# Causal bias for the MLA attention scores: its constant table, SBUF tile and setup, in a two-layer hybrid trunk kernel

A Trainium2 kernel in Tile, reviewed for correctness before it was run.

## The reference

~~~python
import jax, jax.numpy as jnp
from jax import lax
import numpy as np
D_MODEL = 1024
BATCH = 1
SEQ = 512
DEPTH = 2
MIX_WIDTH = D_MODEL
N_GROUPS = 4
GROUP_WIDTH = MIX_WIDTH // N_GROUPS
EPS = 1e-6
ROPE_THETA = 10000.0
MLA_HEADS = 4
MLA_NOPE = 64
MLA_ROPE = 32
MLA_V = GROUP_WIDTH // MLA_HEADS
MLA_Q_LORA = 256
MLA_KV_LORA = 128
ATTN_BLOCK = 128
SG_HEADS = 4
SG_CHUNK = 128
SG_HALF = GROUP_WIDTH
HG_HEADS = 4
HG_KEY = 128
HG_VAL = GROUP_WIDTH // HG_HEADS
HG_CHUNK = 64
RET_HEADS = 4
RET_QK = 64
RET_V = GROUP_WIDTH // RET_HEADS
RET_CHUNK = 128
D_FF = 2816
PLE_DIM = 256
IN_SPLITS = (MLA_Q_LORA, MLA_KV_LORA, MLA_ROPE,
             SG_HALF, SG_HALF,
             HG_HEADS * HG_KEY, HG_HEADS * HG_KEY, HG_HEADS * HG_VAL, HG_HEADS * HG_VAL,
             RET_HEADS * RET_QK, RET_HEADS * RET_QK, RET_HEADS * RET_V, RET_HEADS * RET_V)
IN_WIDTH = sum(IN_SPLITS)
kernel_name = 'hybrid_parallel_mla_sgu_hgrn2_retention_macaron'
def rmsnorm(x, g):
    xf = x.astype(jnp.float32)
    y = xf * lax.rsqrt(jnp.mean(xf * xf, axis=-1, keepdims=True) + EPS)
    return (y * g.astype(jnp.float32)).astype(x.dtype)
def layernorm(x, g):
    xf = x.astype(jnp.float32)
    xc = xf - jnp.mean(xf, axis=-1, keepdims=True)
    y = xc * lax.rsqrt(jnp.mean(xc * xc, axis=-1, keepdims=True) + EPS)
    return (y * g.astype(jnp.float32)).astype(x.dtype)
def swiglu(x, w_gate, w_up, w_down):
    return (jax.nn.silu(x @ w_gate) * (x @ w_up)) @ w_down
def rope(x, positions):
    d = x.shape[-1]
    inv = ROPE_THETA ** (-jnp.arange(0, d, 2, dtype=jnp.float32) / d)
    ang = positions.astype(jnp.float32)[..., None] * inv
    cos = jnp.cos(ang)[:, :, None, :]
    sin = jnp.sin(ang)[:, :, None, :]
    x1, x2 = jnp.split(x.astype(jnp.float32), 2, axis=-1)
    return jnp.concatenate([x1 * cos - x2 * sin, x1 * sin + x2 * cos], axis=-1).astype(x.dtype)
def mla_mixer(c_q, c_kv, k_pe, positions, q_norm, w_uq, kv_norm, w_ukv):
    B, S, _ = c_q.shape
    q = (rmsnorm(c_q, q_norm) @ w_uq).reshape(B, S, MLA_HEADS, MLA_NOPE + MLA_ROPE)
    q = jnp.concatenate([q[..., :MLA_NOPE], rope(q[..., MLA_NOPE:], positions)], axis=-1)
    kv = (rmsnorm(c_kv, kv_norm) @ w_ukv).reshape(B, S, MLA_HEADS, MLA_NOPE + MLA_V)
    k_rot = rope(k_pe[:, :, None, :], positions)
    k = jnp.concatenate([kv[..., :MLA_NOPE],
                         jnp.broadcast_to(k_rot, (B, S, MLA_HEADS, MLA_ROPE))], axis=-1)
    v = kv[..., MLA_NOPE:]
    scale = (MLA_NOPE + MLA_ROPE) ** -0.5
    nb = S // ATTN_BLOCK
    qb = (q * scale).reshape(B, nb, ATTN_BLOCK, MLA_HEADS, MLA_NOPE + MLA_ROPE).transpose(1, 0, 3, 2, 4)
    kh = k.transpose(0, 2, 1, 3)
    vh = v.transpose(0, 2, 1, 3)
    key_idx = jnp.arange(S)
    def query_block(args):
        q_blk, bi = args
        s = jnp.einsum('bhqd,bhkd->bhqk', q_blk, kh).astype(jnp.float32)
        q_idx = bi * ATTN_BLOCK + jnp.arange(ATTN_BLOCK)
        s = jnp.where(key_idx[None, :] <= q_idx[:, None], s, -jnp.inf)
        pr = jax.nn.softmax(s, axis=-1).astype(vh.dtype)
        return jnp.einsum('bhqk,bhkd->bhqd', pr, vh)
    o = lax.map(query_block, (qb, jnp.arange(nb)))
    return o.transpose(1, 0, 3, 2, 4).reshape(B, S, MLA_HEADS * MLA_V)
def spatial_gating_mixer(z_u, z_v, ln_g, w_s, b_s):
    B, S, _ = z_u.shape
    u = jax.nn.gelu(z_u, approximate=False)
    v = layernorm(jax.nn.gelu(z_v, approximate=False), ln_g)
    n = S // SG_CHUNK
    vh = v.reshape(B, n, SG_CHUNK, SG_HEADS, SG_HALF // SG_HEADS)
    causal = jnp.tril(jnp.ones((SG_CHUNK, SG_CHUNK), dtype=bool))
    w = jnp.where(causal[None], w_s, 0.0).astype(v.dtype)
    mixed = jnp.einsum('hts,bnshd->bnthd', w, vh) + b_s.T[None, None, :, :, None]
    return u * mixed.reshape(B, S, SG_HALF)
def hgrn2_mixer(q, f, i, g, lb, norm_g):
    B, S, _ = q.shape
    f32 = jnp.float32
    forget = lb + (1.0 - lb) * jax.nn.sigmoid(f.astype(f32))
    log_f = jnp.log(forget)
    k = 1.0 - forget
    n = S // HG_CHUNK
    def chunks(t, d):
        return t.astype(f32).reshape(B, n, HG_CHUNK, HG_HEADS, d).transpose(1, 0, 3, 2, 4)
    qc, kc, gc = chunks(q, HG_KEY), chunks(k, HG_KEY), chunks(log_f, HG_KEY)
    vc = chunks(i, HG_VAL)
    causal = jnp.tril(jnp.ones((HG_CHUNK, HG_CHUNK), dtype=bool))[None, None, :, :, None]
    def step(state, inp):
        qt, kt, vt, gt = inp
        b = jnp.cumsum(gt, axis=2)
        diff = jnp.where(causal, b[:, :, :, None, :] - b[:, :, None, :, :], -jnp.inf)
        scores = jnp.einsum('bhtk,bhtsk,bhsk->bhts', qt, jnp.exp(diff), kt)
        o = (jnp.einsum('bhts,bhsv->bhtv', scores, vt)
             + jnp.einsum('bhtk,bhkv->bhtv', qt * jnp.exp(b), state))
        b_last = b[:, :, -1:, :]
        new_state = (jnp.exp(b_last[:, :, 0, :])[..., None] * state
                     + jnp.einsum('bhsk,bhsv->bhkv', kt * jnp.exp(b_last - b), vt))
        return new_state, o
    state0 = jnp.zeros((B, HG_HEADS, HG_KEY, HG_VAL), f32)
    _, o = lax.scan(step, state0, (qc, kc, vc, gc))
    o = o.transpose(1, 0, 3, 2, 4).reshape(B, S, HG_HEADS, HG_VAL)
    o = o * lax.rsqrt(jnp.mean(o * o, axis=-1, keepdims=True) + EPS) * norm_g.astype(f32).reshape(HG_HEADS, HG_VAL)
    gate = jax.nn.silu(g.astype(f32)).reshape(B, S, HG_HEADS, HG_VAL)
    return (o * gate).reshape(B, S, HG_HEADS * HG_VAL).astype(q.dtype)
def retention_mixer(q, k, v, g, positions, norm_g):
    B, S, _ = q.shape
    f32 = jnp.float32
    H, C = RET_HEADS, RET_CHUNK
    n = S // C
    qr = rope(q.reshape(B, S, H, RET_QK), positions).astype(f32)
    kr = rope(k.reshape(B, S, H, RET_QK), positions).astype(f32) * (RET_QK ** -0.5)
    vr = v.reshape(B, S, H, RET_V).astype(f32)
    def chunks(t):
        return t.reshape(B, n, C, H, t.shape[-1]).transpose(0, 3, 1, 2, 4)
    qh, kh, vh = chunks(qr), chunks(kr), chunks(vr)
    lg = jnp.log1p(-jnp.power(2.0, -(5.0 + jnp.arange(H, dtype=f32))))
    pos = jnp.arange(C, dtype=f32)
    rel = pos[:, None] - pos[None, :]
    decay = jnp.where(rel >= 0, jnp.exp(jnp.maximum(rel, 0.0)[None] * lg[:, None, None]), 0.0)
    scores = jnp.einsum('bhntd,bhnsd->bhnts', qh, kh) * decay[None, :, None]
    o = jnp.einsum('bhnts,bhnse->bhnte', scores, vh)
    k_dec = kh * jnp.exp((C - 1.0 - pos)[None, :] * lg[:, None])[None, :, None, :, None]
    kv = jnp.einsum('bhnsd,bhnse->bhnde', k_dec, vh)
    cidx = jnp.arange(n, dtype=f32)
    gap = cidx[:, None] - 1.0 - cidx[None, :]
    cross = jnp.where(gap >= 0, jnp.exp(C * jnp.maximum(gap, 0.0)[None] * lg[:, None, None]), 0.0)
    state = jnp.einsum('hnm,bhmde->bhnde', cross, kv)
    q_dec = qh * jnp.exp((pos + 1.0)[None, :] * lg[:, None])[None, :, None, :, None]
    o = o + jnp.einsum('bhntd,bhnde->bhnte', q_dec, state)
    o = o.transpose(0, 2, 3, 1, 4).reshape(B, S, H, RET_V)
    oc = o - jnp.mean(o, axis=-1, keepdims=True)
    o = oc * lax.rsqrt(jnp.mean(oc * oc, axis=-1, keepdims=True) + EPS) * norm_g.astype(f32).reshape(H, RET_V)
    gate = jax.nn.silu(g.astype(f32)).reshape(B, S, H, RET_V)
    return (o * gate).reshape(B, S, H * RET_V).astype(q.dtype)
def setup_inputs(seed: int = 0) -> dict:
    key = jax.random.key(seed)
    ks = iter(jax.random.split(key, 40))
    f32 = jnp.float32
    def nrm(shape, scale):
        return jax.random.normal(next(ks), shape, f32) * scale
    def gain(shape):
        return 1.0 + 0.01 * jax.random.normal(next(ks), shape, f32)
    L, D = DEPTH, D_MODEL
    return {
        'x': nrm((BATCH, SEQ, D), 1.0),
        'p': nrm((DEPTH, BATCH, SEQ, PLE_DIM), 1.0),
        'positions': jnp.broadcast_to(jnp.arange(SEQ, dtype=jnp.int32), (BATCH, SEQ)),
        'ffn1_norm': gain((L, D)),
        'ffn1_w_gate': nrm((L, D, D_FF), D ** -0.5),
        'ffn1_w_up': nrm((L, D, D_FF), D ** -0.5),
        'ffn1_w_down': nrm((L, D_FF, D), D_FF ** -0.5),
        'mix_norm': gain((L, D)),
        'w_in': nrm((L, D, IN_WIDTH), D ** -0.5),
        'mla_q_norm': gain((L, MLA_Q_LORA)),
        'mla_w_uq': nrm((L, MLA_Q_LORA, MLA_HEADS * (MLA_NOPE + MLA_ROPE)), MLA_Q_LORA ** -0.5),
        'mla_kv_norm': gain((L, MLA_KV_LORA)),
        'mla_w_ukv': nrm((L, MLA_KV_LORA, MLA_HEADS * (MLA_NOPE + MLA_V)), MLA_KV_LORA ** -0.5),
        'sg_ln': gain((L, SG_HALF)),
        'sg_w_s': nrm((L, SG_HEADS, SG_CHUNK, SG_CHUNK), 0.5 * SG_CHUNK ** -0.5),
        'sg_b_s': 1.0 + nrm((L, SG_HEADS, SG_CHUNK), 0.1),
        'hg_lb_logits': nrm((L, HG_HEADS * HG_KEY), 1.0),
        'hg_norm': gain((L, HG_HEADS * HG_VAL)),
        'ret_norm': gain((L, RET_HEADS * RET_V)),
        'w_out': nrm((L, MIX_WIDTH, D), MIX_WIDTH ** -0.5),
        'ffn2_norm': gain((L, D)),
        'ffn2_w_gate': nrm((L, D, D_FF), D ** -0.5),
        'ffn2_w_up': nrm((L, D, D_FF), D ** -0.5),
        'ffn2_w_down': nrm((L, D_FF, D), D_FF ** -0.5),
        'ple_norm': gain((L, D)),
        'ple_w_proj': nrm((L, PLE_DIM, D), PLE_DIM ** -0.5),
        'ple_w_gate': nrm((L, D, D), D ** -0.5),
        'final_norm': gain((D,)),
    }
def reference(x, p, positions, ffn1_norm, ffn1_w_gate, ffn1_w_up, ffn1_w_down,
              mix_norm, w_in, mla_q_norm, mla_w_uq, mla_kv_norm, mla_w_ukv,
              sg_ln, sg_w_s, sg_b_s, hg_lb_logits, hg_norm, ret_norm, w_out,
              ffn2_norm, ffn2_w_gate, ffn2_w_up, ffn2_w_down,
              ple_norm, ple_w_proj, ple_w_gate, final_norm):
    split_points = np.cumsum(IN_SPLITS)[:-1].tolist()
    lb_all = jnp.cumsum(jax.nn.softmax(hg_lb_logits.astype(jnp.float32), axis=0), axis=0)
    lb_all = lb_all - lb_all[0:1]
    h = x
    for l in range(DEPTH):
        h = h + 0.5 * swiglu(rmsnorm(h, ffn1_norm[l]), ffn1_w_gate[l], ffn1_w_up[l], ffn1_w_down[l])
        z = rmsnorm(h, mix_norm[l]) @ w_in[l]
        (c_q, c_kv, k_pe, z_u, z_v, hq, hf, hi, hg,
         rq, rk, rv, rg) = jnp.split(z, split_points, axis=-1)
        y_a = mla_mixer(c_q, c_kv, k_pe, positions, mla_q_norm[l], mla_w_uq[l], mla_kv_norm[l], mla_w_ukv[l])
        y_b = spatial_gating_mixer(z_u, z_v, sg_ln[l], sg_w_s[l], sg_b_s[l])
        y_c = hgrn2_mixer(hq, hf, hi, hg, lb_all[l], hg_norm[l])
        y_d = retention_mixer(rq, rk, rv, rg, positions, ret_norm[l])
        h = h + jnp.concatenate([y_a, y_b, y_c, y_d], axis=-1) @ w_out[l]
        h = h + 0.5 * swiglu(rmsnorm(h, ffn2_norm[l]), ffn2_w_gate[l], ffn2_w_up[l], ffn2_w_down[l])
        gate = jax.nn.sigmoid(rmsnorm(h, ple_norm[l]) @ ple_w_gate[l])
        h = h + (p[l] @ ple_w_proj[l]) * gate
    return rmsnorm(h, final_norm)
_first_inputs = setup_inputs
def setup_inputs(seed=0):
    import zlib
    import numpy as np
    out = dict(_first_inputs(seed))
    spreads = {}
    factors = {'ffn1_norm': 8.0,
     'mix_norm': 4.967,
     'mla_q_norm': 8.0,
     'mla_kv_norm': 8.0,
     'sg_ln': 8.0,
     'hg_norm': 8.0,
     'ret_norm': 8.0,
     'ffn2_norm': 8.0,
     'ple_norm': 8.0,
     'final_norm': 5.601}
    for name, (base, spread) in spreads.items():
        noise = np.random.default_rng([zlib.crc32(name.encode()), seed]).standard_normal(out[name].shape)
        drawn = base * np.exp(spread * noise) if base else spread * noise
        out[name] = __import__('jax').numpy.asarray(drawn.astype(out[name].dtype))
    for name, factor in factors.items():
        out[name] = (out[name] * factor).astype(out[name].dtype)
    return out
_narrow_inputs = setup_inputs
def setup_inputs(seed=0):
    out = dict(_narrow_inputs(seed))
    wider = {'mla_q_norm': 3.6,
     'mla_kv_norm': 3.42,
     'sg_ln': 12.0,
     'sg_b_s': 5.27,
     'hg_norm': 6.34,
     'ret_norm': 6.73,
     'ffn2_norm': 3.96,
     'ple_norm': 12.0,
     'final_norm': 6.28}
    for name, times in wider.items():
        mean = out[name].mean()
        out[name] = (mean + times * (out[name] - mean)).astype(out[name].dtype)
    return out
_drawn_inputs = setup_inputs
def setup_inputs(seed=0):
    import zlib
    import numpy as np
    out = dict(_drawn_inputs(seed))
    spreads = {}
    factors = {}
    for name, (base, spread) in spreads.items():
        noise = np.random.default_rng([zlib.crc32(name.encode()), seed]).standard_normal(out[name].shape)
        drawn = base * np.exp(spread * noise) if base else spread * noise
        out[name] = __import__('jax').numpy.asarray(drawn.astype(out[name].dtype))
    for name, factor in factors.items():
        out[name] = (out[name] * factor).astype(out[name].dtype)
    return out
~~~

## The kernel before

This version gave wrong values:

~~~text
output 0 (1, 512, 1024): relative error 1.763e-01 (under 2e-2 is asked for); farthest at (0, 1, 519): 7.250190734863281 for 18.286540985107422
~~~

~~~python
import math
from contextlib import ExitStack
import numpy as np
import concourse.bass as bass
import concourse.tile as tile
from concourse import mybir
from concourse._compat import with_exitstack
F32 = mybir.dt.float32
F32R = mybir.dt.float32r
BF16 = mybir.dt.bfloat16
I32 = mybir.dt.int32
U8 = mybir.dt.uint8
AF = mybir.ActivationFunctionType
ALU = mybir.AluOpType
AX = mybir.AxisListType
P = 128
D = 1024
T = 512
L = 2
FF = 2816
KD = D // P
NF = FF // P
NFH = NF // 2
NB = T // P
PLE = 256
EPS = 1e-6
HS = 4
HV = 64
RET_QK = 64
RET_CHUNK = 128
MLA_SCALE = (64 + 32) ** -0.5
MAGIC = 12582912.0
TWO_PI = 2.0 * math.pi
C1 = 6.28125
C2 = float(np.float32(math.floor((TWO_PI - C1) * 2**20) / 2**20))
C3 = float(np.float32(TWO_PI - C1 - C2))
PI_LO = float(np.nextafter(np.float32(math.pi), np.float32(0.0)))
LN_MIN = 2.0**-60
V_FFN1, V_MIX, V_FFN2, V_PLE, V_FINAL = 0, 1, 2, 3, 8
NCOL = 9 * KD + L * 3 + L * 4
@with_exitstack
def trunk(ctx, tc, xT, pT, pos, wgu, wdn, winT, winN, wout, wpg, wpp, wmla,
          sgw, sgb, vecs, rows, cst, dec, msk, out):
    nc = tc.nc
    pe, act, dve, pool = nc.tensor, nc.scalar, nc.vector, nc.gpsimd
    cp = ctx.enter_context(tc.tile_pool(name="const", bufs=1))
    hp = ctx.enter_context(tc.tile_pool(name="resid", bufs=1))
    up = ctx.enter_context(tc.tile_pool(name="units", bufs=1))
    wp = ctx.enter_context(tc.tile_pool(name="weights", bufs=1))
    tp = ctx.enter_context(tc.tile_pool(name="temps", bufs=1))
    sp = ctx.enter_context(tc.tile_pool(name="small", bufs=1))
    pp = ctx.enter_context(tc.tile_pool(name="psum", bufs=1, space=bass.MemoryType.PSUM))
    uid = [0]
    def nm(s):
        uid[0] += 1
        return f"{s}{uid[0]}"
    def unit(dt=F32, shape=(P, 2, T), name="u"):
        return up.tile(list(shape), dt, tag="u", bufs=21, name=nm(name))
    def t2(shape=(P, T), dt=F32, name="t"):
        return tp.tile(list(shape), dt, tag="t", bufs=7, name=nm(name))
    def small(cols, name="s"):
        return sp.tile([P, cols], F32, tag="s", bufs=8, name=nm(name))
    def dense(name="d"):
        return pp.tile([P, T], F32, tag="d", bufs=4, name=nm(name))
    def mps(name="m"):
        return pp.tile([P, T], F32, tag="m", bufs=4, name=nm(name))
    h = [hp.tile([P, T], F32, name=f"h{k}") for k in range(KD)]
    vec = cp.tile([P, NCOL], F32, name="vec")
    nc.sync.dma_start(out=vec, in_=vecs)
    for k in range(KD):
        nc.sync.dma_start(out=h[k], in_=xT[:, k, :])
    cs = cp.tile([P, 7 + 2 * P], F32, name="cs")
    nc.scalar.dma_start(out=cs, in_=cst)
    ident = cs[:, 7:7 + P]
    caus = cs[:, 7 + P:7 + 2 * P]
    mk = cp.tile([P, 6, P], U8, name="mk")
    nc.scalar.dma_start(out=mk, in_=msk)
    eps = cp.tile([P, 1], F32, name="eps")
    pool.memset(eps, EPS)
    one1 = cp.tile([1, 1], F32, name="one1")
    pool.memset(one1, 1.0)
    ones = {}
    for n in (D, 256, 128):
        ones[n] = cp.tile([P, P], F32, name=f"ones{n}")
        pool.memset(ones[n], 1.0 / n)
    idb = cp.tile([P, P], BF16, name="idb")
    act.copy(idb, ident)
    negb = cp.tile([P, P], BF16, name="negb")
    def gain(i, k):
        return vec[:, i * KD + k:i * KD + k + 1]
    def weights(src, cols):
        raw = wp.tile([P, 2048], F32, tag="raw", bufs=2, name=nm("wr"))
        nc.sync.dma_start(out=raw[:, :cols], in_=src)
        hi = wp.tile([P, 2048], F32R, tag="whi", bufs=2, name=nm("wh"))
        lo = wp.tile([P, 2048], F32R, tag="wlo", bufs=2, name=nm("wl"))
        act.copy(hi[:, :cols], raw[:, :cols])
        dve.tensor_tensor(lo[:, :cols], raw[:, :cols], hi[:, :cols].bitcast(F32), op=ALU.subtract)
        return hi, lo
    def mm3(o, a, b, start, stop):
        pe.matmul(o, lhsT=a[0], rhs=b[0], start=start, stop=False)
        pe.matmul(o, lhsT=a[0], rhs=b[1], start=False, stop=False)
        pe.matmul(o, lhsT=a[1], rhs=b[0], start=False, stop=stop)
    def wpart(w, c0, n=P):
        return w[0][:, c0:c0 + n], w[1][:, c0:c0 + n]
    def xpart(x, c0=0, n=T):
        return x[:, 0, c0:c0 + n], x[:, 1, c0:c0 + n]
    def split(src, g=None, name="x"):
        x = unit(F32R, name=name)
        if g is None:
            act.copy(x[:, 0], src)
            dve.tensor_tensor(x[:, 1], src, x[:, 0].bitcast(F32), op=ALU.subtract)
        else:
            act.activation(x[:, 0], src, AF.Copy, scale=g)
            dve.scalar_tensor_tensor(x[:, 1], src, g, x[:, 0].bitcast(F32), op0=ALU.mult, op1=ALU.subtract)
        return x
    def rsqrt_refined(dst, src, scr):
        act.activation(dst, src, AF.Ln, bias=eps)
        act.activation(dst, dst, AF.Exp, scale=-0.5)
        dve.tensor_tensor(scr, dst, dst, op=ALU.mult)
        dve.scalar_tensor_tensor(scr, src, EPS, scr, op0=ALU.add, op1=ALU.mult)
        dve.tensor_scalar(scr, scr, -0.5, 1.5, op0=ALU.mult, op1=ALU.add)
        dve.tensor_tensor(dst, dst, scr, op=ALU.mult)
    def mean_rsqrt(acc, n, name):
        s = mps("ss")
        pe.matmul(s, lhsT=ones[n], rhs=acc, start=True, stop=True)
        r = tp.tile([P, T], F32, tag="r", bufs=3, name=nm(name))
        scr = t2()
        rsqrt_refined(r, s, scr)
        return r
    class Norm:
        def __init__(self, gi):
            self.gi = gi
            self.x = [None] * KD
            self.acc = None
        def add(self, k):
            self.x[k] = split(h[k], gain(self.gi, k))
            self.square(k)
        def square(self, k):
            if self.acc is None:
                self.acc = tp.tile([P, T], F32, tag="acc", bufs=2, name=nm("acc"))
                act.activation(self.acc, h[k], AF.Square)
            else:
                sq = t2(name="sq")
                act.activation(sq, h[k], AF.Square)
                dve.tensor_tensor(self.acc, self.acc, sq, op=ALU.add)
        def scale(self):
            self.r = mean_rsqrt(self.acc, D, "r")
            return self.r
    def columns(r, name):
        c = sp.tile([P, NB], F32, tag="rc", bufs=4, name=nm(name))
        q = mps("rc")
        for i in range(NB):
            pe.matmul(q[:, i:i + 1], lhsT=r[0:1, i * P:(i + 1) * P], rhs=one1, start=True, stop=True)
        dve.tensor_copy(c, q[:, :NB])
        return c
    def ffn(idx, norm, done):
        x = norm.x
        r = norm.scale()
        rh = tp.tile([P, T], F32, tag="r", bufs=3, name=nm("rh"))
        act.mul(rh, r, 0.5)
        for half in range(2):
            hid = []
            for f in range(NFH):
                w = weights(wgu[idx, half * NFH + f], 2048)
                ps = []
                for m in range(2):
                    o = dense("gu")
                    for k in range(KD):
                        mm3(o, wpart(w, (m * KD + k) * P), xpart(x[k]), k == 0, k == KD - 1)
                    ps.append(o)
                g = t2(name="g")
                dve.tensor_tensor(g, ps[0], r, op=ALU.mult)
                act.activation(g, g, AF.Silu)
                dve.tensor_tensor(g, g, ps[1], op=ALU.mult)
                hid.append(split(g, name="hid"))
            for m in range(KD):
                w = weights(wdn[idx, half, m], NFH * P)
                o = dense("dn")
                for f in range(NFH):
                    mm3(o, wpart(w, f * P), xpart(hid[f]), f == 0, f == NFH - 1)
                t = t2(name="dn")
                dve.tensor_tensor(t, o, rh, op=ALU.mult)
                dve.tensor_tensor(h[m], h[m], t, op=ALU.add)
                if half == 1:
                    done(m)
    pin = t2((P, T), I32, name="pin")
    nc.scalar.dma_start(out=pin, in_=pos)
    posf = t2(name="posf")
    tabs = {}
    def sine(dst, inv, phase, turn):
        a, n = t2(name="ang"), t2(name="turn")
        dve.tensor_scalar(a, posf, inv, None, op0=ALU.mult)
        dve.tensor_scalar(n, a, 1.0 / TWO_PI, turn, op0=ALU.mult, op1=ALU.add)
        dve.tensor_scalar(n, n, MAGIC, None, op0=ALU.add)
        dve.tensor_scalar(n, n, MAGIC, None, op0=ALU.subtract)
        for c in (C1, C2, C3):
            dve.scalar_tensor_tensor(a, n, -c, a, op0=ALU.mult, op1=ALU.add)
        dve.tensor_scalar(a, a, phase, PI_LO, op0=ALU.add, op1=ALU.min)
        dve.tensor_scalar(a, a, -PI_LO, None, op0=ALU.max)
        act.activation(dst, a, AF.Sin)
    def rope_tables():
        dve.tensor_copy(posf, pin)
        tm = cp.tile([P, T], F32, name="tabM")
        sine(tm, cs[:, 0:1], cs[:, 1:2], cs[:, 2:3])
        dve.tensor_scalar(tm, tm, cs[:, 3:4], None, op0=ALU.mult)
        pool.memset(tm[0:64], 1.0)
        tabs["m"] = tm
        co, si = t2(name="co"), t2(name="si")
        sine(co, cs[:, 4:5], cs[:, 5:6], cs[:, 6:7])
        sine(si, cs[:, 4:5], 0.0, 0.0)
        for j, s in enumerate("qk"):
            dt_ = t2(name="dec")
            nc.scalar.dma_start(out=dt_, in_=dec[j])
            for nme, src in (("c", co), ("s", si)):
                tb = cp.tile([P, T], F32, name=f"tab{nme}{s}")
                dve.tensor_tensor(tb, src, dt_, op=ALU.mult)
                tabs[nme + s] = tb
        dve.tensor_scalar(negb, caus, 1.0, None, op0=ALU.mult)
    def to_T(y):
        res = []
        for c in range(2):
            o = mps("yT")
            for i in range(NB):
                pe.transpose(o[:, i * P:(i + 1) * P], y[:, i, c * P:(c + 1) * P], ident)
            res.append(split(o, name="yT"))
        return res
    def blocks_out(o, st, v, c0):
        for i in range(NB):
            for j in range(i + 1):
                pe.matmul(o[:, i * HV:(i + 1) * HV], lhsT=st[j, i], rhs=v(j)[:, c0:c0 + HV],
                          start=j == 0, stop=j == i)
    def small_rsqrt(v):
        a, b = small(16), small(16)
        n = v.shape[-1]
        a, b = a[:, :n], b[:, :n]
        rsqrt_refined(a, v, b)
        return a
    def mixers(l, norm, done):
        x = norm.x
        wT = {}
        def tchunk(j):
            b = j // 2
            if b not in wT:
                wT[b] = weights(winT[l, b], 2048)
            o = dense("z")
            for k in range(KD):
                mm3(o, wpart(wT[b], ((j % 2) * KD + k) * P), xpart(x[k]), k == 0, k == KD - 1)
            return o
        def natural(j, evac):
            ws = [weights(winN[l, 2 * j + e], 2048) for e in range(2)]
            for i in range(NB):
                o = dense("n")
                for k in range(KD):
                    mm3(o, xpart(x[k], i * P, P), wpart(ws[k // 4], (k % 4) * T, T), k == 0, k == KD - 1)
                evac(i, o)
        def nat_tile(name):
            a = [unit(name=name) for _ in range(2)]
            return lambda i: a[i // 2][:, i % 2]
        r = norm.scale()
        rc = columns(r, "rc")
        lbv = vec[:, 9 * KD + L * 3:]
        if l:
            m_, e0, e1 = small(4), small(4), small(4)
            l0, l1 = lbv[:, 0:4], lbv[:, 4:8]
            dve.tensor_tensor(m_[:, :4], l0, l1, op=ALU.max)
            dve.tensor_tensor(e0, l0, m_, op=ALU.subtract)
            dve.tensor_tensor(e1, l1, m_, op=ALU.subtract)
            act.activation(e0, e0, AF.Exp)
            act.activation(e1, e1, AF.Exp)
            dve.tensor_tensor(m_, e0, e1, op=ALU.add)
            dve.reciprocal(m_, m_)
            lb = sp.tile([P, 4], F32, tag="lb", bufs=1, name="lb")
            dve.tensor_tensor(e0, e0, m_, op=ALU.mult)
            dve.tensor_tensor(e1, e1, m_, op=ALU.mult)
            dve.tensor_tensor(lb, e0, e1, op=ALU.add)
            dve.tensor_tensor(lb, lb, e0, op=ALU.subtract)
            omlb = sp.tile([P, 4], F32, tag="omlb", bufs=1, name="omlb")
            dve.tensor_scalar(omlb, lb, -1.0, 1.0, op0=ALU.mult, op1=ALU.add)
        hg = []
        for b in range(2):
            f = unit(name="f")
            for e in range(2):
                o = tchunk(4 * b + e)
                dve.tensor_tensor(f[:, e], o, r, op=ALU.mult)
            q = unit(name="q")
            for e in range(2):
                o = tchunk(4 * b + 2 + e)
                dve.tensor_tensor(q[:, e], o, r, op=ALU.mult)
            a, m1 = unit(name="a"), unit(name="m1")
            dve.tensor_scalar(m1, f, 0.0, -1.0, op0=ALU.max, op1=ALU.mult)
            dve.tensor_scalar(f, f, 0.0, None, op0=ALU.min)
            act.activation(a, f, AF.Exp)
            bb = unit(name="b")
            act.activation(bb, m1, AF.Exp)
            if l:
                for e in range(2):
                    hh = 2 * b + e
                    dve.scalar_tensor_tensor(f[:, e], bb[:, e], lb[:, hh:hh + 1], a[:, e], op0=ALU.mult, op1=ALU.add)
                dve.tensor_scalar(f, f, LN_MIN, None, op0=ALU.max)
                act.activation(f, f, AF.Ln)
            dve.tensor_tensor(a, a, bb, op=ALU.add)
            act.activation(a, a, AF.Ln)
            dve.tensor_tensor(f, f, a, op=ALU.subtract)
            dve.tensor_tensor(m1, m1, a, op=ALU.subtract)
            act.activation(m1, m1, AF.Exp)
            if l:
                for e in range(2):
                    hh = 2 * b + e
                    dve.tensor_scalar(m1[:, e], m1[:, e], omlb[:, hh:hh + 1], None, op0=ALU.mult)
            hg.append((q, m1, f))
        V = nat_tile("v")
        def ev_v(i, o):
            act.activation(V(i), o, AF.Copy, scale=rc[:, i:i + 1])
        natural(0, ev_v)
        yc = unit(shape=(P, NB, 256), name="yc")
        for b in range(2):
            q, kk, c = hg[b]
            std = [tp.tile([P, NB, P], F32, tag="std", bufs=2, name=nm("std")) for _ in range(2)]
            sto = [tp.tile([P, 6, P], F32, tag="sto", bufs=2, name=nm("sto")) for _ in range(2)]
            for e in range(2):
                o = mps("dg").rearrange("p (j t) -> p j t", j=NB)
                for j in range(NB):
                    s_ = slice(j * P, (j + 1) * P)
                    pe.matmul(o[:, j], lhsT=kk[:, e, s_], rhs=q[:, e, s_], start=True, stop=True)
                dve.tensor_tensor(std[e], o, ident.unsqueeze(1).to_broadcast([P, NB, P]), op=ALU.mult)
            for lev in range(9):
                w = 1 << lev
                tt = unit(name="lev")
                ex = unit(name="ex")
                def view(z, side):
                    return z.rearrange("p e (n s w) -> p (e n) s w", s=2, w=w)[:, :, side, :]
                nbk = 2 * T // (2 * w)
                exl = ex[:, 0].rearrange("p (n w) -> p n w", w=w)
                exr = ex[:, 1].rearrange("p (n w) -> p n w", w=w)
                tot = c.rearrange("p e (n s w) -> p (e n) s w", s=2, w=w)[:, :, 0, w - 1:w].to_broadcast([P, nbk, w])
                act.activation(exr, view(c, 1), AF.Exp)
                dve.tensor_tensor(view(tt, 1), exr, view(q, 1), op=ALU.mult)
                if lev:
                    dve.tensor_tensor(exl, tot, view(c, 0), op=ALU.subtract)
                    act.activation(exl, exl, AF.Exp)
                    dve.tensor_tensor(view(tt, 0), exl, view(kk, 0), op=ALU.mult)
                else:
                    act.copy(view(tt, 0), view(kk, 0))
                if lev < 8:
                    dve.tensor_tensor(view(c, 1), view(c, 1), tot, op=ALU.add)
                for e in range(2):
                    te = tt[:, e]
                    if lev < 6:
                        o = mps("lv")
                        for j in range(NB):
                            s_ = slice(j * P, (j + 1) * P)
                            pe.matmul(o[:, s_], lhsT=te[:, s_], rhs=te[:, s_], start=True, stop=True)
                        dve.copy_predicated(std[e], mk[:, lev].unsqueeze(1).to_broadcast([P, NB, P]),
                                            o.rearrange("p (j t) -> p j t", j=NB))
                    elif lev == 6:
                        o = mps("lv")
                        for j in range(NB):
                            pe.matmul(o[0:64, j * 64:(j + 1) * 64], lhsT=te[:, j * P:j * P + 64],
                                      rhs=te[:, j * P + 64:(j + 1) * P], start=True, stop=True)
                        act.copy(std[e][0:64, :, 64:P], o[0:64, 0:256].rearrange("p (j t) -> p j t", j=NB))
                    elif lev == 7:
                        o = mps("lv")
                        for j in range(2):
                            a0 = 2 * j * P
                            pe.matmul(o[:, j * P:(j + 1) * P], lhsT=te[:, a0:a0 + P], rhs=te[:, a0 + P:a0 + 2 * P],
                                      start=True, stop=True)
                        act.copy(sto[e][:, 4:6], o[:, 0:256].rearrange("p (j t) -> p j t", j=2))
                    else:
                        o = mps("lv")
                        for j in range(2):
                            pe.matmul(o[:, j * 256:(j + 1) * 256], lhsT=te[:, j * P:(j + 1) * P], rhs=te[:, 256:512],
                                      start=True, stop=True)
                        act.copy(sto[e][:, 0:4], o.rearrange("p (j t) -> p j t", j=4))
            for e in range(2):
                hh = 2 * b + e
                st = {(j, j): std[e][:, j] for j in range(NB)}
                st[0, 2], st[0, 3], st[1, 2], st[1, 3], st[0, 1], st[2, 3] = (sto[e][:, n] for n in range(6))
                o = mps("oc")
                blocks_out(o, st, V, hh * HV)
                act.copy(yc[:, :, hh * HV:(hh + 1) * HV], o[:, 0:256].rearrange("p (i d) -> p i d", i=NB))
        rot = {}
        for j, s in enumerate("qk"):
            tb = []
            for nme in "cs":
                t = t2(name="tr")
                dve.tensor_tensor(t, tabs[nme + s], r, op=ALU.mult)
                tb.append(t)
            oa, ob = tchunk(8 + 2 * j), tchunk(9 + 2 * j)
            u = unit(name="rot")
            t = t2(name="ro")
            dve.tensor_tensor(u[:, 0], oa, tb[0], op=ALU.mult)
            dve.tensor_tensor(t, ob, tb[1], op=ALU.mult)
            dve.tensor_tensor(u[:, 0], u[:, 0], t, op=ALU.subtract)
            t = t2(name="ro")
            dve.tensor_tensor(u[:, 1], oa, tb[1], op=ALU.mult)
            dve.tensor_tensor(t, ob, tb[0], op=ALU.mult)
            dve.tensor_tensor(u[:, 1], u[:, 1], t, op=ALU.add)
            hd = unit(name="rh")
            for hh in range(HS):
                for e in range(2):
                    p0 = 64 * (hh % 2) + 32 * e
                    nc.gpsimd.dma_start(out=hd[p0:p0 + 32, hh // 2], in_=u[32 * hh:32 * hh + 32, e])
            rot[s] = hd
        yd = unit(shape=(P, NB, 256), name="yd")
        for hh in range(HS):
            p0 = 64 * (hh % 2)
            kq, kk = rot["q"][p0:p0 + 64, hh // 2], rot["k"][p0:p0 + 64, hh // 2]
            std = tp.tile([P, NB, P], F32, tag="std", bufs=2, name=nm("std"))
            sto = tp.tile([P, 6, P], F32, tag="sto", bufs=2, name=nm("sto"))
            o = mps("rd").rearrange("p (j t) -> p j t", j=NB)
            for j in range(NB):
                s_ = slice(j * P, (j + 1) * P)
                pe.matmul(o[:, j], lhsT=kk[:, s_], rhs=kq[:, s_], start=True, stop=True)
            dve.tensor_tensor(std, o, caus.unsqueeze(1).to_broadcast([P, NB, P]), op=ALU.mult)
            o = mps("ro")
            pe.matmul(o[:, 0:384], lhsT=kk[:, 0:P], rhs=kq[:, P:T], start=True, stop=True)
            act.copy(sto[:, 0:3], o[:, 0:384].rearrange("p (j t) -> p j t", j=3))
            o = mps("ro")
            pe.matmul(o[:, 0:256], lhsT=kk[:, P:2 * P], rhs=kq[:, 256:T], start=True, stop=True)
            pe.matmul(o[:, 256:384], lhsT=kk[:, 256:384], rhs=kq[:, 384:T], start=True, stop=True)
            act.copy(sto[:, 3:6], o[:, 0:384].rearrange("p (j t) -> p j t", j=3))
            st = {(j, j): std[:, j] for j in range(NB)}
            st[0, 1], st[0, 2], st[0, 3], st[1, 2], st[1, 3], st[2, 3] = (sto[:, n] for n in range(6))
            o = mps("od")
            blocks_out(o, st, V, 256 + hh * HV)
            act.copy(yd[:, :, hh * HV:(hh + 1) * HV], o[:, 0:256].rearrange("p (i d) -> p i d", i=NB))
        ov = tchunk(12)
        ckv = t2(name="ckv")
        dve.tensor_tensor(ckv, ov, r, op=ALU.mult)
        sq = t2(name="sq")
        act.activation(sq, ckv, AF.Square)
        rkv = mean_rsqrt(sq, 128, "rkv")
        rkvc = columns(rkv, "rkvc")
        g0 = 9 * KD + l * 3
        ckx = split(ckv, vec[:, g0 + 2:g0 + 3])
        op_ = tchunk(13)
        tr = t2(name="tr")
        dve.tensor_tensor(tr[64:P], tabs["m"][64:P], r[64:P], op=ALU.mult)
        ta, tb = t2(name="ka"), t2(name="kb")
        dve.tensor_tensor(ta[64:96], op_[64:96], tr[64:96], op=ALU.mult)
        dve.tensor_tensor(tb[64:96], op_[96:128], tr[96:128], op=ALU.mult)
        krot = t2(name="krot")
        dve.tensor_tensor(krot[64:96], ta[64:96], tb[64:96], op=ALU.add)
        dve.tensor_tensor(krot[96:128], ta[64:96], tb[64:96], op=ALU.add)
        cqx = []
        cq = unit(name="cq")
        acc = t2(name="acc")
        for e in range(2):
            o = tchunk(14 + e)
            dve.tensor_tensor(cq[:, e], o, r, op=ALU.mult)
            if e == 0:
                act.activation(acc, cq[:, e], AF.Square)
            else:
                sq = t2(name="sq")
                act.activation(sq, cq[:, e], AF.Square)
                dve.tensor_tensor(acc, acc, sq, op=ALU.add)
            cqx.append(split(cq[:, e], vec[:, g0 + e:g0 + e + 1]))
        rq = mean_rsqrt(acc, 256, "rq")
        tabq = t2(name="tabq")
        dve.scalar_tensor_tensor(tabq, tabs["m"], MLA_SCALE, rq, op0=ALU.mult, op1=ALU.mult)
        wm = weights(wmla[l], 1536)
        qh, kh = [], []
        for b in range(2):
            qt, kt = unit(name="qh"), unit(name="kh")
            for e in range(2):
                hh = 2 * b + e
                o = dense("uq")
                for k in range(2):
                    mm3(o, wpart(wm, (k * HS + hh) * P), xpart(cqx[k]), k == 0, k == 1)
                dve.tensor_tensor(qt[:, e], o, tabq, op=ALU.mult)
            o = dense("uk")
            mm3(o, wpart(wm, 1024 + b * P), xpart(ckx), True, True)
            for e in range(2):
                p0 = 64 * e
                dve.tensor_tensor(kt[0:64, e], o[p0:p0 + 64], rkv[p0:p0 + 64], op=ALU.mult)
            act.copy(kt[64:P], krot[64:P].unsqueeze(1).to_broadcast([64, 2, T]))
            qh += [qt[:, 0], qt[:, 1]]
            kh += [kt[:, 0], kt[:, 1]]
        va = unit(shape=(P, NB, 256), name="va")
        for i in range(NB):
            o = dense("uv")
            mm3(o[:, 0:256], xpart(ckx, i * P, P), wpart(wm, 1280, 256), True, True)
            act.activation(va[:, i], o[:, 0:256], AF.Copy, scale=rkvc[:, i:i + 1])
        ya = unit(shape=(P, NB, 256), name="ya")
        for hh in range(HS):
            oo = mps("oa")
            ls = small(NB, "ls")
            for i in range(NB):
                n = (i + 1) * P
                o = mps("sc")
                pe.matmul(o[:, :n], lhsT=qh[hh][:, i * P:n], rhs=kh[hh][:, 0:n], start=True, stop=False)
                pe.matmul(o[:, i * P:n], lhsT=idb, rhs=negb, start=False, stop=True)
                mx = small(1, "mx")
                dve.tensor_reduce(out=mx, in_=o[:, :n], axis=AX.X, op=ALU.max, negate=True)
                pr = t2(name="pr")
                act.activation(pr[:, :n], o[:, :n], AF.Exp, bias=mx, accum_out=ls[:, i:i + 1])
                o = mps("pt")
                for j in range(i + 1):
                    pe.transpose(o[:, j * P:(j + 1) * P], pr[:, j * P:(j + 1) * P], ident)
                pt = t2(name="pt")
                act.copy(pt[:, :n], o[:, :n])
                for j in range(i + 1):
                    pe.matmul(oo[:, i * HV:(i + 1) * HV], lhsT=pt[:, j * P:(j + 1) * P],
                              rhs=va[:, j, hh * HV:(hh + 1) * HV], start=j == 0, stop=j == i)
            rl = small(NB, "rl")
            dve.reciprocal(rl, ls)
            dve.tensor_tensor(ya[:, :, hh * HV:(hh + 1) * HV], oo[:, 0:256].rearrange("p (i d) -> p i d", i=NB),
                              rl.unsqueeze(2).to_broadcast([P, NB, HV]), op=ALU.mult)
        yTa = to_T(ya)
        UV = nat_tile("uv")
        def ev_uv(i, o):
            act.activation(UV(i), o, AF.Gelu, scale=rc[:, i:i + 1])
        natural(1, ev_uv)
        rw = tp.tile([P, 3, 256], F32, tag="rows", bufs=1, name=nm("rows"))
        nc.scalar.dma_start(out=rw, in_=rows[l])
        ws = tp.tile([P, HS, P], F32, tag="ws", bufs=1, name=nm("ws"))
        nc.scalar.dma_start(out=ws, in_=sgw[l])
        bs = sp.tile([P, HS], F32, tag="bs", bufs=2, name=nm("bs"))
        nc.scalar.dma_start(out=bs, in_=sgb[l])
        dve.tensor_tensor(ws, ws, caus.unsqueeze(1).to_broadcast([P, HS, P]), op=ALU.mult)
        vn = unit(shape=(P, NB, 256), name="vn")
        for i in range(NB):
            st6, mv = small(6), small(2)
            dve.bn_stats(out=st6, in_=UV(i)[:, 256:512])
            dve.bn_aggr(out=mv, in_=st6)
            rs = small_rsqrt(mv[:, 1:2])
            dve.tensor_scalar(vn[:, i], UV(i)[:, 256:512], mv[:, 0:1], rs, op0=ALU.subtract, op1=ALU.mult)
        dve.tensor_tensor(vn, vn, rw[:, 0].unsqueeze(1).to_broadcast([P, NB, 256]), op=ALU.mult)
        yb = unit(shape=(P, NB, 256), name="yb")
        for g in range(2):
            o = mps("sg").rearrange("p (e i d) -> p e i d", e=2, i=NB)
            for e in range(2):
                hh = 2 * g + e
                pe.matmul(o[:, e], lhsT=ws[:, hh], rhs=vn[:, :, hh * HV:(hh + 1) * HV], start=True, stop=True)
            for e in range(2):
                hh = 2 * g + e
                for i in range(NB):
                    dve.scalar_tensor_tensor(yb[:, i, hh * HV:(hh + 1) * HV], o[:, e, i], bs[:, hh:hh + 1],
                                             UV(i)[:, hh * HV:(hh + 1) * HV], op0=ALU.add, op1=ALU.mult)
        yTb = to_T(yb)
        G = nat_tile("g")
        def ev_g(i, o):
            act.activation(G(i), o, AF.Silu, scale=rc[:, i:i + 1])
            dve.tensor_tensor(G(i), G(i), rw[:, 1:3].rearrange("p a b -> p (a b)"), op=ALU.mult)
        natural(2, ev_g)
        def group_norm(y, center, c0):
            v = y.rearrange("p i (g d) -> p (i g) d", d=HV)
            n = NB * HS
            if center:
                mu = small(n)
                dve.tensor_reduce(out=mu, in_=v, axis=AX.X, op=ALU.add)
                dve.tensor_scalar(mu, mu, 1.0 / HV, None, op0=ALU.mult)
                dve.tensor_tensor(v, v, mu.unsqueeze(2).to_broadcast([P, n, HV]), op=ALU.subtract)
            sq = unit(shape=(P, n, HV), name="sq")
            act.activation(sq, v, AF.Square)
            ss = small(n)
            dve.tensor_reduce(out=ss, in_=sq, axis=AX.X, op=ALU.add)
            dve.tensor_scalar(ss, ss, 1.0 / HV, None, op0=ALU.mult)
            rs = small_rsqrt(ss)
            dve.tensor_tensor(v, v, rs.unsqueeze(2).to_broadcast([P, n, HV]), op=ALU.mult)
            for i in range(NB):
                dve.tensor_tensor(y[:, i], y[:, i], G(i)[:, c0:c0 + 256], op=ALU.mult)
            return to_T(y)
        yTc = group_norm(yc, False, 0)
        yTd = group_norm(yd, True, 256)
        yT = yTa + yTb + yTc + yTd
        for b in range(4):
            w = weights(wout[l, b], 2048)
            for e in range(2):
                m = 2 * b + e
                o = dense("y")
                for k in range(KD):
                    mm3(o, wpart(w, (e * KD + k) * P), xpart(yT[k]), k == 0, k == KD - 1)
                dve.tensor_tensor(h[m], h[m], o, op=ALU.add)
                done(m)
    def ple(l, norm, done):
        x = norm.x
        px = []
        for k in range(2):
            pr = t2(name="p")
            nc.sync.dma_start(out=pr, in_=pT[l, :, k, :])
            px.append(split(pr, name="px"))
        w2 = weights(wpp[l], 2048)
        r = norm.scale()
        for b in range(4):
            w = weights(wpg[l, b], 2048)
            for e in range(2):
                m = 2 * b + e
                o = dense("pp")
                for k in range(2):
                    mm3(o, wpart(w2, (m * 2 + k) * P), xpart(px[k]), k == 0, k == 1)
                pj = t2(name="pj")
                act.copy(pj, o)
                o = dense("pg")
                for k in range(KD):
                    mm3(o, wpart(w, (e * KD + k) * P), xpart(x[k]), k == 0, k == KD - 1)
                g = t2(name="pg")
                dve.tensor_tensor(g, o, r, op=ALU.mult)
                act.activation(g, g, AF.Sigmoid)
                dve.tensor_tensor(g, g, pj, op=ALU.mult)
                dve.tensor_tensor(h[m], h[m], g, op=ALU.add)
                done(m)
    norm = Norm(V_FFN1)
    for k in range(KD):
        norm.add(k)
    for l in range(L):
        nxt = Norm(4 * l + V_MIX)
        ffn(2 * l, norm, nxt.add)
        if l == 0:
            rope_tables()
        norm, nxt = nxt, Norm(4 * l + V_FFN2)
        mixers(l, norm, nxt.add)
        norm, nxt = nxt, Norm(4 * l + V_PLE)
        ffn(2 * l + 1, norm, nxt.add)
        last = l == L - 1
        norm, nxt = nxt, Norm(V_FINAL if last else 4 * (l + 1) + V_FFN1)
        ple(l, norm, nxt.square if last else nxt.add)
        norm = nxt
    r = norm.scale()
    for k in range(KD):
        o = t2(name="fin")
        dve.scalar_tensor_tensor(o, h[k], gain(V_FINAL, k), r, op0=ALU.mult, op1=ALU.mult)
        nc.sync.dma_start(out=out[:, k, :], in_=o)
def _shape_constants():
    f = np.float32
    cst = np.zeros((P, 7 + 2 * P), f)
    inv16 = (10000.0 ** (-np.arange(0, 32, 2, dtype=f) / f(32))).astype(f)
    inv32 = (10000.0 ** (-np.arange(0, 64, 2, dtype=f) / f(64))).astype(f)
    p = np.arange(P)
    cst[64:, 0] = inv16[p[64:] % 16]
    cst[64:96, 1] = math.pi / 2
    cst[64:96, 2] = 0.25
    cst[:, 3] = 1.0
    cst[96:112, 3] = -1.0
    cst[:, 4] = inv32[p % 32]
    cst[:, 5] = math.pi / 2
    cst[:, 6] = 0.25
    cst[:, 7:7 + P] = np.eye(P)
    cst[:, 7 + P:] = (p[None, :] >= p[:, None])
    gam = np.log1p(-np.exp2(-(5.0 + np.arange(HS))))[p // 32]
    t = np.arange(T) - T // 2
    dec = np.stack([np.exp(gam[:, None] * t), np.exp(-gam[:, None] * t) * RET_QK**-0.5]).astype(f)
    s, tt = p[:, None], p[None, :]
    msk = np.zeros((P, 6, P), np.uint8)
    for lev in range(6):
        w = 1 << lev
        msk[:, lev] = (s // (2 * w) == tt // (2 * w)) & (s % (2 * w) < w) & (tt % (2 * w) >= w)
    return cst, dec, msk
def _layout(i):
    a = {k: np.asarray(v) for k, v in i.items()}
    con = np.ascontiguousarray
    lead = lambda w, n: w.reshape(w.shape[0], n, P, w.shape[-1])
    r = {}
    r["xT"] = con(a["x"][0].T.reshape(KD, P, T).transpose(1, 0, 2))
    r["pT"] = con(a["p"][:, 0].transpose(0, 2, 1).reshape(L, 2, P, T).transpose(0, 2, 1, 3))
    r["pos"] = con(np.broadcast_to(a["positions"][0][None], (P, T)))
    def gu(w):
        return w.reshape(L, KD, P, NF, P).transpose(0, 3, 2, 1, 4)
    g = [np.stack([gu(a[f"ffn{n}_w_gate"]), gu(a[f"ffn{n}_w_up"])], axis=3) for n in (1, 2)]
    r["wgu"] = con(np.stack(g, axis=1).reshape(2 * L, NF, P, 2 * KD * P))
    def dn(w):
        return w.reshape(L, 2, NFH, P, KD, P).transpose(0, 1, 4, 3, 2, 5)
    r["wdn"] = con(np.stack([dn(a["ffn1_w_down"]), dn(a["ffn2_w_down"])], axis=1).reshape(2 * L, 2, KD, P, NFH * P))
    w = a["w_in"]
    o = np.cumsum([0, 256, 128, 32, 256, 256, 512, 512, 256, 256, 256, 256, 256, 256])
    CQ, CKV, KPE, ZU, ZV, HQ, HF, HI, HG, RQ, RK, RV, RG = o[:-1]
    n = np.arange
    pe = KPE + n(32)
    sw = KPE + (n(32) + 16) % 32
    half = lambda b, e: (b + 64 * n(HS)[:, None] + 32 * e + n(32)[None, :]).ravel()
    hd = lambda b, j: b + j * P + n(P)
    ch = []
    for b in range(2):
        ch += [hd(HF, 2 * b), hd(HF, 2 * b + 1), hd(HQ, 2 * b), hd(HQ, 2 * b + 1)]
    ch += [half(RQ, 0), half(RQ, 1), half(RK, 0), half(RK, 1), hd(CKV, 0),
           np.concatenate([pe, sw, pe, sw]), hd(CQ, 0), hd(CQ, 1)]
    wt = w[:, :, np.concatenate(ch)].reshape(L, KD, P, 8, 2, P)
    r["winT"] = con(wt.transpose(0, 3, 2, 4, 1, 5).reshape(L, 8, P, 2048))
    nat = np.concatenate([n(256) + c for c in (HI, RV, ZU, ZV, HG, RG)])
    wn = w[:, :, nat].reshape(L, 2, 4, P, 3, T)
    r["winN"] = con(wn.transpose(0, 4, 1, 3, 2, 5).reshape(L, 6, P, 2048))
    def sq(w):
        return con(w.reshape(L, KD, P, 4, 2, P).transpose(0, 3, 2, 4, 1, 5).reshape(L, 4, P, 2048))
    r["wout"], r["wpg"] = sq(a["w_out"]), sq(a["ple_w_gate"])
    r["wpp"] = con(a["ple_w_proj"].reshape(L, 2, P, KD, P).transpose(0, 2, 3, 1, 4).reshape(L, P, 2048))
    qc = np.concatenate([96 * hh + np.concatenate([n(96), 64 + (n(32) + 16) % 32]) for hh in range(HS)])
    uq = a["mla_w_uq"][:, :, qc].reshape(L, 2, P, HS * P).transpose(0, 2, 1, 3).reshape(L, P, 1024)
    kv = a["mla_w_ukv"].reshape(L, P, HS, 2, 64).transpose(0, 1, 3, 2, 4).reshape(L, P, 512)
    r["wmla"] = con(np.concatenate([uq, kv], axis=2))
    r["sgw"] = con(a["sg_w_s"].transpose(0, 3, 1, 2))
    r["sgb"] = con(a["sg_b_s"].transpose(0, 2, 1))
    col = lambda v: v.reshape(-1, P).T
    vs = []
    for l in range(L):
        vs += [col(a[k][l]) for k in ("ffn1_norm", "mix_norm", "ffn2_norm", "ple_norm")]
    vs.append(col(a["final_norm"]))
    for l in range(L):
        vs += [col(a["mla_q_norm"][l]), col(a["mla_kv_norm"][l])]
    vs += [col(a["hg_lb_logits"][l]) for l in range(L)]
    r["vecs"] = con(np.concatenate(vs, axis=1))
    rows = np.stack([a["sg_ln"], a["hg_norm"], a["ret_norm"]], axis=1)
    r["rows"] = con(np.broadcast_to(rows[:, None], (L, P, 3, 256)))
    r["cst"], r["dec"], r["msk"] = _shape_constants()
    return r
_ORDER = ["xT", "pT", "pos", "wgu", "wdn", "winT", "winN", "wout", "wpg", "wpp", "wmla",
          "sgw", "sgb", "vecs", "rows", "cst", "dec", "msk"]
def kernel(**inputs):
    import concourse.bacc as _bacc
    from concourse.bass_utils import run_bass_kernel_spmd as _run
    nc = _bacc.Bacc("TRN2", target_bir_lowering=False, num_devices=1)
    laid = _layout(inputs)
    arrays, args = {}, []
    for name in _ORDER:
        a = laid[name]
        arrays[f"in_{name}"] = a
        args.append(nc.dram_tensor(f"in_{name}", a.shape, mybir.dt.from_np(a.dtype), kind="ExternalInput").ap())
    args.append(nc.dram_tensor("out_h", (P, KD, T), F32, kind="ExternalOutput").ap())
    with tile.TileContext(nc) as tc:
        trunk(tc, *args)
    r = _run(nc, [arrays], core_ids=[0])
    got = r.results[0]["out_h"]
    return np.ascontiguousarray(got.transpose(1, 0, 2).reshape(D, T).T)[None]
~~~

## The change

The kernel adds a causal bias to each diagonal block of the MLA scores by a second matmul into the same PSUM accumulation: a bf16 identity times a bf16 bias tile `negb`. The change builds that bias on the host as a third 128x128 table in `cst`, with 0 where the key is at or before the query and -1e30 elsewhere. It widens `cs` to hold the table and fills `negb` once during setup with a ScalarE copy. The old construction from `caus` inside `rope_tables` goes away.

~~~diff
--- before.py
+++ after.py
@@ -68,9 +68,9 @@
     vec = cp.tile([P, NCOL], F32, name="vec")
     nc.sync.dma_start(out=vec, in_=vecs)
     for k in range(KD):
         nc.sync.dma_start(out=h[k], in_=xT[:, k, :])
-    cs = cp.tile([P, 7 + 2 * P], F32, name="cs")
+    cs = cp.tile([P, 7 + 3 * P], F32, name="cs")
     nc.scalar.dma_start(out=cs, in_=cst)
     ident = cs[:, 7:7 + P]
     caus = cs[:, 7 + P:7 + 2 * P]
     mk = cp.tile([P, 6, P], U8, name="mk")
@@ -85,8 +85,9 @@
         pool.memset(ones[n], 1.0 / n)
     idb = cp.tile([P, P], BF16, name="idb")
     act.copy(idb, ident)
     negb = cp.tile([P, P], BF16, name="negb")
+    act.copy(negb, cs[:, 7 + 2 * P:7 + 3 * P])
     def gain(i, k):
         return vec[:, i * KD + k:i * KD + k + 1]
     def weights(src, cols):
         raw = wp.tile([P, 2048], F32, tag="raw", bufs=2, name=nm("wr"))
@@ -214,9 +215,8 @@
             for nme, src in (("c", co), ("s", si)):
                 tb = cp.tile([P, T], F32, name=f"tab{nme}{s}")
                 dve.tensor_tensor(tb, src, dt_, op=ALU.mult)
                 tabs[nme + s] = tb
-        dve.tensor_scalar(negb, caus, 1.0, None, op0=ALU.mult)
     def to_T(y):
         res = []
         for c in range(2):
             o = mps("yT")
@@ -622,9 +622,9 @@
         dve.scalar_tensor_tensor(o, h[k], gain(V_FINAL, k), r, op0=ALU.mult, op1=ALU.mult)
         nc.sync.dma_start(out=out[:, k, :], in_=o)
 def _shape_constants():
     f = np.float32
-    cst = np.zeros((P, 7 + 2 * P), f)
+    cst = np.zeros((P, 7 + 3 * P), f)
     inv16 = (10000.0 ** (-np.arange(0, 32, 2, dtype=f) / f(32))).astype(f)
     inv32 = (10000.0 ** (-np.arange(0, 64, 2, dtype=f) / f(64))).astype(f)
     p = np.arange(P)
     cst[64:, 0] = inv16[p[64:] % 16]
@@ -635,9 +635,10 @@
     cst[:, 4] = inv32[p % 32]
     cst[:, 5] = math.pi / 2
     cst[:, 6] = 0.25
     cst[:, 7:7 + P] = np.eye(P)
-    cst[:, 7 + P:] = (p[None, :] >= p[:, None])
+    cst[:, 7 + P:7 + 2 * P] = p[None, :] >= p[:, None]
+    cst[:, 7 + 2 * P:] = np.where(p[None, :] <= p[:, None], 0.0, -1e30)
     gam = np.log1p(-np.exp2(-(5.0 + np.arange(HS))))[p // 32]
     t = np.arange(T) - T // 2
     dec = np.stack([np.exp(gam[:, None] * t), np.exp(-gam[:, None] * t) * RET_QK**-0.5]).astype(f)
     s, tt = p[:, None], p[None, :]
~~~

## The check

The check is the build for the chip, then a run in the instruction-level simulator with its race detector on. The run must end, and the outputs must be finite and agree with the reference within bounds. The ways it can end:

A. it passes
B. a data race: two accesses to the same memory (SBUF, PSUM or DRAM) that nothing orders, a PSUM bank conflict among them
C. a semaphore race: a wait that different increments can meet, or an increment or clear that is not ordered with a wait and can change what the wait sees
D. deadlock or hang: instructions wait on each other for ever, whether the build finds the cycle, the simulator stops, or the run times out
E. NaN or inf turns up in an output or on the way
F. wrong values: finite, but they differ from the reference by more than the check allows
G. a read of memory that was never written or still holds another tile's data, or an access out of bounds
H. the build refuses the kernel: no space, an operand or instruction that the hardware rules do not allow, or a check of the builder such as low-precision accumulation
I. the chip stops the program with an error

## The review, before the run

**Mask orientation, the place of highest risk.** `pe.matmul(o[:, :n], lhsT=qh[hh][:, i * P:n], rhs=kh[hh][:, 0:n], ...)` puts queries on partitions and keys on the free axis. The bias matmul `lhsT=idb, rhs=negb` yields `negb[query, key]`, since the identity is symmetric. The table `np.where(p[None, :] <= p[:, None], 0.0, -1e30)` is 0 for key <= query, which is the reference's condition. Only the diagonal block `i * P:n` needs it, because later keys are never computed. The old tile held +1 where key >= query, so nothing was masked. With gains near 8 the scores spread over roughly 50, softmax is almost one-hot, and early tokens pick future keys. That fits the earlier worst error at token 1.

**Numerics of -1e30.** It is finite in fp32 and bf16. Products in the identity matmul are 0 or -1e30, so no inf arises. Unmasked scores receive exactly 0. Each row keeps its diagonal key, so `mx` is an ordinary number. Masked entries go through Exp to 0, and `ls` is at least about 1.

**PSUM accumulation.** The score matmul has `start=True, stop=False` over `:n`. The bias matmul has `start=False` on a subset of those columns, so every bit it meets is set and it adds. Both target one `mps` bank of 512 fp32. Groups in `oo` run one after another, so a later start clears only bits of finished columns.

**Layout of `cst`.** Host width `7 + 3 * P` = 391 matches the `cs` tile. `caus` is still `7 + P:7 + 2 * P`, and the host now bounds that slice. The retention diagonal and `ws` still get t >= s in their [s, t] layouts.

**Ordering.** The `cs` DMA, then `act.copy(negb, ...)`, then the PE reads are tracked by Tile. `negb` has its own single-buffer slot, is written once and is never reused. Removing the VectorE write creates no slot wait.

**Space.** Approximate bytes per partition are:
- const 15,040 and resid 16,384
- units 21 x 4096 = 86,016
- weights 49,152
- temps 39,936
- small 768

The total is about 207,300, against the roughly 208 KiB (212,992) the Trainium skill's SBUF page gives as usable. The change adds 512. PSUM stays at 4 + 4 banks.

**Could a second value fault remain?** These were traced against the reference:
- FFN: `rh` carries 0.5·r for the unscaled up branch, and the weight layouts agree.
- MLA rope: q rows are nope, rope·cos, swapped·±sin; k repeats `krot` in both upper quarters, so the dot product is the rotated one. `tabq` carries scale and `rq`; `rkv` and `rkvc` cover k and v.
- HGRN2: forget is (a + lb·bb)/(a + bb) and k is bb/(a + bb) times 1 - lb. Levels w = 1 to 256 cover every s < t, the diagonal comes from `ident`, and the six `sto` blocks match their `st` keys.
- Retention: chunk and cross decay together give exp((t-s)·lg), which the centred `dec` tables reproduce. Exponents stay near 8.
- SGU: `ws` is [s, t] times `caus`, the bias is per t, and layernorm uses `rw[:, 0]`.
- `yT` order a, b, c, d matches `w_out`; PLE, the final norm and the output transpose agree.

**Precision.** Projections use three-term float32r splits and the remaining score matmuls are fp32. Even with sharp softmax this leaves ample room below 2e-2. Only the identity and the bias are bf16, and both 0 and 1 are exact there.

**Races, deadlock, legality.** The preceding version built, ran to the end and failed only on values. The instruction kinds here are the same, and the new copy has the form of `act.copy(idb, ident)`.

Least trust goes to the MLA score path, because its near one-hot softmax would magnify any leftover error in q, k or the mask.

Chances: A 0.90, B 0.005, C 0.005, D 0.01, E 0.01, F 0.045, G 0.005, H 0.015, I 0.005.

Forecast: A

## The result

The version passed the check.

## Why

The two versions differ only in the bias table, where it is stored and how `negb` is filled. The earlier one ended with relative error 1.763e-01, and this one passes. So the old bias was enough to break the bound, and nothing left in the kernel exceeds it on this input.

**What the bias was.** `dve.tensor_scalar(negb, caus, 1.0, None, op0=ALU.mult)` copied `caus`, which is 1 where the free index is at or above the partition index. The score block has queries on partitions and keys on the free axis, so the query's own key and all later keys of the diagonal block received +1 and none was masked. Token 1 could then attend to keys 2 to 127 of its block, which fits the worst element at `(0, 1, 519)`. With q and k gains near 8, scores spread over tens, so an unmasked later key can take most of a row's weight.

**Orientation.** `pe.matmul(o[:, i * P:n], lhsT=idb, rhs=negb, start=False, stop=True)` computes the identity's transpose times `negb`, which is `negb` itself, indexed by query and key. The host table is 0 where `p[None, :] <= p[:, None]`, which matches the reference's `key_idx <= q_idx`. Swapping the operands would have applied the transpose and hidden past keys instead (not run).

**Fill value.** -1e30 is finite in bf16; its rounding there does not matter. Adding an ordinary score leaves it hugely negative, so Exp gives 0. A fill of -inf would have met the identity's zeros in the matmul, and 0 times -inf is NaN (not run).

**Accumulation.** The score matmul opens the bank with `start=True` over `:n`, and the bias covers a subset of those columns without it. The Trainium skill's page "PSUM — Partial Sum Buffer" says such a write adds where the column's bit is set. By that page's account of the hardware, `start=True` on the bias would replace the diagonal scores with the bias alone (not run).

**Table layout.** The host array and `cs` are both `7 + 3 * P` = 391 columns. `caus` keeps its slice `7 + P:7 + 2 * P`, so the retention diagonal and the spatial-gating weights still read the old table. Widening only one of the two would have given the `cs` load unequal shapes (not run).

**Order and space.** `negb` is written once, by `act.copy(negb, cs[:, 7 + 2 * P:7 + 3 * P])`, after the load of `cs` in code order and before any score matmul. Tile turns load-to-copy and copy-to-matmul into waits. The extra table costs 512 bytes per partition, and the review's total of about 207,300 stays below the roughly 208 KiB.

**What is not settled.** The passing run gives no error figure, so the remaining margin is unknown. No run isolates the other mixers or the three-term float32r split. Their share of the error is reasoned from the code, and one set of inputs is all that is known to have been tried.

## On a chip

The pass leaves open how ScalarE's table-based Exp, Ln, Sin, Gelu and Silu, and the float32r products, round on silicon when near one-hot attention follows. The Trainium skill's page "ScalarE: Activation LUTs" reports `exp` off by up to 165 ULP as measured on trn2 over inputs in [1, 2); nothing shown says how closely the simulator follows that, and no chip run is shown.

## The review in hindsight

The forecast was right. The deciding step was to fix the axes first, "queries on partitions and keys on the free axis", then show that the identity matmul yields `negb[query, key]`, and compare that with the reference's condition.

It also explained the earlier failure from the code: the old tile held +1 where the key is at or after the query, which fits an error at token 1. It then did not assume that one repaired cause meant no others. It walked the FFN, rope, HGRN2, retention, gating and output layouts against the reference, which is what justified a high chance for a pass.

One small gap concerns precision. The line "both 0 and 1 are exact there" leaves out that -1e30 is rounded in bf16. The rounding is harmless, because any value of that size drives Exp to 0; the review says that masked entries go to 0 but does not mention the rounding.

## What to carry to other kernels

When a mask enters through a matmul, write down which axis is the query and which the key, work out what `lhsT` and `rhs` give, and compare each side of the diagonal with the reference. A causal 0/1 table is not an additive mask: the hidden side needs a large finite negative value, and the visible side, diagonal included, needs 0. When a shared constant array grows, check the host width, the tile width and the bounds of every existing slice together.
